# A change to a kernel

A Trainium2 kernel in raw Bass. Each change is traced through the code before it is run; then its result is given, and at the end why.

## The inputs

From the reference program:

~~~python
D_MODEL = 1024
BATCH = 1
SEQ = 256
DEPTH = 1
GRID_W = 64
CTX_LEN = 256
N_HEADS = 4
D_KEY = D_MODEL // 2
D_VAL = D_MODEL
HEAD_K = D_KEY // N_HEADS
HEAD_V = D_VAL // N_HEADS
DECAY_RANK = 16
DECAY_TAU = 16.0
CHUNK = 64
D_CONV = D_MODEL
CONV_W = 3
D_FF = ((-(-8 * D_MODEL // 3)) + 255) // 256 * 256
EPS = 1e-6
IN_SPLITS = (D_KEY, D_KEY, D_VAL, D_VAL, 2 * DECAY_RANK, D_CONV, D_CONV, D_CONV, D_MODEL, D_MODEL)
N_IN = sum(IN_SPLITS)
Q_BLOCK = 128
D_FF_2 = 2816
FFN_RES_WEIGHT = 0.5
ADA_SUBLAYERS = 3
ADA_WIDTH = ADA_SUBLAYERS * 3 * D_MODEL
MLA_HEADS = 8
MLA_Q_RANK = 256
MLA_KV_RANK = 128
MLA_NOPE = 64
MLA_ROPE = 32
MLA_V = 64
ROPE_THETA = 10000.0
CA_HEADS = 8
CA_HEAD_DIM = 64
CA_LEFT_CHUNKS = 8
CA_BAND = CA_LEFT_CHUNKS + 1
MAX_REL_DIST = 256
CA_WIDTH = CA_HEADS * CA_HEAD_DIM
MLA_OUT_WIDTH = MLA_HEADS * MLA_V
W_IN_COLS = MLA_Q_RANK + MLA_KV_RANK + MLA_ROPE + 3 * CA_WIDTH + 2 * D_MODEL
NEG_INF = -1e30
_drawn_inputs = setup_inputs
def setup_inputs(seed=0):
    out = dict(first_inputs(seed))
    for name, value in second_inputs(seed + 1).items():
        if name != "x":
            out[name + "_2"] = value
    return out
def setup_inputs(seed=0):
    import zlib
    import numpy as np
    out = dict(_drawn_inputs(seed))
    spreads = {}
    factors = {'ctx': 2.909,
     'c_ctx': 4.092,
     'b_ada': 4.261,
     'g_mix': 6.292,
     'w_dec_up': 3.168,
     'b_dec': 38.377,
     'g_head': 64.0,
     'g_ffn': 29.118,
     'g_final': 2.794,
     'mla_q_norm_2': 8.0,
     'mla_kv_norm_2': 3.252,
     'rel_bias_2': 4.617,
     'ffn2_norm_2': 3.999}
    for name, (base, spread) in spreads.items():
        noise = np.random.default_rng([zlib.crc32(name.encode()), seed]).standard_normal(out[name].shape)
        drawn = base * np.exp(spread * noise) if base else spread * noise
        out[name] = __import__('jax').numpy.asarray(drawn.astype(out[name].dtype))
    for name, factor in factors.items():
        out[name] = (out[name] * factor).astype(out[name].dtype)
    return out
~~~

## The kernel

This version passes the check below. Parts that the changes do not touch are left out, as marked.

~~~python
import math
from contextlib import ExitStack
import concourse.bass as bass
from concourse import mybir
F32 = mybir.dt.float32
F32R = mybir.dt.float32r
U32 = mybir.dt.uint32
I32 = mybir.dt.int32
ALU = mybir.AluOpType
ACT = mybir.ActivationFunctionType
AX = mybir.AxisListType
P = 128
D = 1024
T = 256
TT = T // P
KD = D // P
EPS = 1e-6
H1, HK, HV = 4, 128, 256
RANK = 16
CH = 64
NC = T // CH
DFF = 2816
NF = DFF // 256
H2 = 8
NOPE, ROPE, VD = 64, 32, 64
HR = ROPE // 2
QH = NOPE + ROPE
NEG = -1e30
QR, KVR = 256, 128
UC = 256
# ... lines 31 to 41 left out
N1, N2, NFF = len(P1), len(P2), 3 * NF
BASE_P1 = 0
BASE_FFN = [N1, N1 + NFF, N1 + 2 * NFF + N2]
# ... lines 45 to 47 left out
GLA_U0, GLA_U1 = P1.index(("cb", 0)), P1.index(("conv_out", 3))
TOKEN_MAJOR = ("v", "g", "mix_out", "ql", "kl", "cv", "out2")
def unit_banks(base, plan):
    banks, held, before = [], {}, []
# ... lines 52 to 54 left out
        elif kind in DUAL:
            b = [4, 5] if n % 2 == 0 else [6, 7]
        elif kind in ("uq", "ukv"):
            b = [0, 1, 2, 3]
        elif kind in ("bra", "brb"):
# ... lines 60 to 83 left out
for _kind in ("mla", "ca"):
    JOBS += [(_kind, 0, (0, 2, 4, 6)), (_kind, 0, (1, 3, 5, 7))]
    JOBS += [(_kind, 1, hs) for hs in ((0, 2), (1, 3), (4, 6), (5, 7))]
NJ = len(JOBS)
ADA = []
for _blk, _col in ((0, 2), (0, 3), (0, 4), (1, 0), (1, 1),
                   (0, 5), (1, 2), (1, 3), (1, 4), (1, 5),
                   (1, 6), (1, 7), (1, 8)):
# ... lines 92 to 97 stand in the diff
NORM_UNITS = {2: (4, 8), 3: (12, 16), 4: (28, 32), 5: (40, 44)}
VEC = {"g_mix": 0, "g_ffn": 8, "ffn1_norm_2": 16, "mix_norm_2": 24, "ffn2_norm_2": 32,
# ... lines 100 to 107 stand in the diff
        def sb(name, shape, dt=F32):
            return ctx.enter_context(nc.sbuf_tensor(name, shape, dt))
        def sem(name):
            return ctx.enter_context(nc.semaphore(name))
        X = sb("X", [P, TT, D])
# ... lines 113 to 115 left out
        ada_raw = sb("ada_raw", [P, KD, UC])
# ... lines 117 to 145 left out
        c3 = cols(KD, 3)
        shift = cols(2, KD)
        scale = cols(2, KD)
        ss = cols(16)
        rstd = cols(16)
        oss = cols(8)
        orstd = cols(8)
# ... lines 153 to 157 left out
        acc = at(0, 20 * UC)
# ... lines 159 to 168 left out
        on = v_l
        v_c = at3(32, TT, D)
        sigb = at3(32, KD, T)
        qT1 = at3(40, H1, T)
        kT1 = at3(44, H1, T)
        siga = at3(40, KD, T)
        kTc = at3(48, H1, T)
        Bc = at(52, 512)
        Dm = at(54, 512)
        q_in = at(56, 512)
        k_in = at(58, 512)
        k_out = at(60, 512)
        q_out = at(62, 512)
# ... lines 182 to 213 left out
        k_ctx = at(64, 512)
        cav = at3(68, TT, 512)
        U = at(72, 2048)
# ... lines 217 to 240 left out
        act_chain = sem("act_chain")
        dve_chain = sem("dve_chain")
# ... lines 243 to 248 stand in the diff
        vec_in = sem("vec_in")
        x_in = [sem("x_in0"), sem("x_in1")]
# ... lines 251 to 272 left out
        hlo_done = sem("hlo_done")
        zd_mm = sem("zd_mm")
        z_abs = sem("z_abs")
        z_log = sem("z_log")
        z_min = sem("z_min")
        la_done = sem("la_done")
        scan_done = sem("scan_done")
        ex_done = sem("ex_done")
        kc_done = sem("kc_done")
        dm_done = sem("dm_done")
        eq_done = sem("eq_done")
        qk_done = sem("qk_done")
# ... lines 285 to 292 left out
        osq_done = sem("osq_done")
        orstd_done = sem("orstd_done")
# ... lines 295 to 344 left out
        evac_sem = {"act": act_evac, "dve": dve_evac}
        def ring(u):
# ... lines 347 to 352 stand in the diff
            return a * i + b
        def feed_forward_steps(eng, f, step):
            first = 1
            if f == 0:
                for i in range(1, 4):
                    step(i, i)
                first = 4
            end = NF - 1 if f < 2 else NF - 4
            with eng.Fori(0, (end - first) // 3) as j:
                for m in range(3):
                    step((j, first + m), first + m)
            for i in range(end, NF - 1):
                step(i, i)
        def cview(w, c0, n=UC):
            return w.rearrange("(k p) n -> p k n", p=P)[:, :, c0:c0 + n]
        def unit_source(kind, n):
            w1, w2 = a["w_in"][0], a["w_in_2"][0]
            first = {"dd": (w1, DD0), "k": (w1, K0), "v": (w1, V0), "q": (w1, Q0), "g": (w1, G0), "cb": (w1, CB0),
# ... lines 371 to 393 left out
        def _(sp):
            def load_unit(u, kind, n):
                src, k, w = unit_source(kind, n)
                if u >= RING:
                    sp.wait_ge(lo_ready, u - RING + 1)
                dst = raw[ring(u)][:, 0:k * w].rearrange("p (k w) -> p k w", k=k)
# ... lines 400 to 406 stand in the diff
                u0 = BASE_FFN[f]
                w_in = w_in.rearrange("(k p) n -> p k n", p=P)
                w_out = w_out.rearrange("(k p) n -> p k n", p=P)
                def load(u, i, src, k):
                    sp.wait_ge(lo_ready, lin(3, i, u - RING + 1))
# ... lines 412 to 417 left out
                def step(i, m):
                    load(u0 + 2, i, w_in[:, :, piece(UC, i, UC, UC)], KD)
                    load(u0 + 3, i, w_in[:, :, piece(UC, i, DFF + UC, UC)], KD)
                    load(u0 + 4, i, w_out[:, piece(2, i, 0, 2), :], 2)
                    if f < 2:
# ... lines 423 to 429 stand in the diff
                step(0, 0)
                feed_forward_steps(sp, f, step)
                load(u0 + 3 * NF - 1, 0, w_out[:, 2 * (NF - 1):2 * NF, :], 2)
            for s, name in enumerate(("c", "c_ctx", "c_2")):
                src = a[name] if name == "c_ctx" else a[name].rearrange("o n -> (o n)")
                sp.dma_start(craw[:, s, :], src.rearrange("(p k) -> p k", k=KD)).then_inc(c_in, 16)
            for j in range(8):
                if j == 2:
                    for name, r0 in VEC.items():
                        v = a[name]
                        n = math.prod(v.shape) // P
                        src = bass.AP(tensor=v.tensor, offset=0, ap=[[P, n], [1, P]])
                        sp.dma_start(vrows[r0:r0 + n, :], src).then_inc(vec_in, 16)
                    for name, r0, n in (("b_ada", 0, 48), ("b_ada_2", 48, 72)):
                        src = bass.AP(tensor=a[name].tensor, offset=0, ap=[[P, n], [1, P]])
                        sp.dma_start(brows[r0:r0 + n, :], src).then_inc(vec_in, 16)
                sp.dma_start(ada0[j], a["w_ada"][0].rearrange("(p k) n -> p k n", k=KD)[:, :, UC * j:UC * j + UC])\
                    .then_inc(start_ada[j], 16)
                if j == 3:
                    sp.dma_start(ctxX, a["ctx"].rearrange(tok, p=P)).then_inc(x_in[0], 16)
# ... lines 450 to 460 stand in the diff
            if stop >= 2:
                load_ffn(0)
                sp.wait_ge(x_ready, 2)
                for q, name in enumerate(("g_final", "final_norm_2")):
                    if q == 0:
                        sp.dma_start(finrow[q], a[name].partition_broadcast(P)).then_inc(fin_in, 16)
                rb = a["rel_bias_2"]
                sp.dma_start(U, bass.AP(tensor=rb.tensor, offset=129 * H2, ap=[[H2, P], [1, T * H2]])).then_inc(u_in, 16)
                sp.dma_start(posi.bitcast(I32), a["positions_2"].rearrange("o (t p) -> p (o t)", p=P),
                             allow_slow_non_contiguous=True).then_inc(pos_in, 16)
            if stop >= 3:
                load_ffn(1)
# ... lines 473 to 483 stand in the diff
                sp.dma_start(finrow[1], a["final_norm_2"].partition_broadcast(P)).then_inc(fin_in, 16)
# ... lines 485 to 488 left out
            for t in range(TT):
                if stop >= 5:
                    sp.wait_ge(out_done, t + 1)
                    sp.dma_start(yv[:, t, :], XN[:, t, :]).then_inc(stored, 16)
                else:
                    sp.wait_ge(x_ready, 2 * stop)
                    sp.dma_start(yv[:, t, :], X[:, t, :]).then_inc(stored, 16)
            sp.wait_ge(stored, 32)
# ... lines 497 to 510 left out
        def gla_pass(g):
            d, p = divmod(g, 2)
            return d, p, [c if d == 0 else NC - 1 - c for c in range(NC)]
        def pair3(v):
            return v.rearrange("p (h t) -> p h t", h=2)
        @block.gpsimd
        def _(pool):
            n_chain = [0]
            def link(ins):
                n_chain[0] += 1
                ins.then_inc(pool_chain, 1)
                pool.wait_ge(pool_chain, n_chain[0])
            def root(dst, src, width):
                link(nc.gpsimd.tensor_scalar(dst, src, 1.0 / width, EPS, ALU.mult, ALU.add))
                return nc.gpsimd.tensor_tensor(dst, dst, mhalf[:, 0:dst.shape[1]], ALU.pow)
# ... lines 526 to 529 left out
            def norm(n):
                for t in range(TT):
                    c = 2 * n + t
                    pool.wait_ge(sq_done, c + 1)
                    root(rstd[:, c:c + 1], ss[:, c:c + 1], D).then_inc(rstd_done, 1)
            def full_norm(q):
                for t in range(TT):
# ... lines 537 to 542 stand in the diff
                                    pattern=[[-1, P]], channel_multiplier=1).then_inc(ident_done, 1)
            norm(0)
# ... lines 545 to 554 left out
            link(nc.gpsimd.affine_select(out=causal[0][:, CH:P], in_=causal[0][:, CH:P], compare_op=ALU.is_ge,
                                         fill=0.0, base=-CH, pattern=[[0, CH]], channel_multiplier=1))
            link(nc.gpsimd.affine_select(out=causal[1][:, 0:CH], in_=causal[1][:, 0:CH], compare_op=ALU.is_ge,
                                         fill=0.0, base=CH - 1, pattern=[[0, CH]], channel_multiplier=-1))
# ... lines 559 to 578 stand in the diff
            pool.wait_ge(on_done, 8)
            gate_bias(0)
            for n in range(4):
                pool.wait_ge(act_evac, EV1[P1.index(("gb", n))][1])
                y = yT[:, 2 * n:2 * n + 2, :]
# ... lines 584 to 592 left out
                    ins = nc.gpsimd.memset(inv[:, f:f + 1], float(10000.0 ** (-2.0 * f / ROPE)))
                ins.then_inc(inv_done, 1)
# ... lines 595 to 603 stand in the diff
                full_norm(1)
        @block.scalar
        def _(act):
            n_chain = [0]
            def link(ins):
                n_chain[0] += 1
                ins.then_inc(act_chain, 1)
                act.wait_ge(act_chain, n_chain[0])
            def run(o, i, f=ACT.Copy, **kw):
                return nc.scalar.activation(o, i, f, **kw)
            def split(u, i=0):
# ... lines 615 to 617 left out
                if not isinstance(i, int) or u + 3 * i >= RING:
                    act.wait_ge(unit_used, lin(3, i, u - RING + 1))
                run(whi[ring(u)][:], raw[ring(u)][:]).then_inc(hi_ready, 1)
            def squares(n):
                for t in range(TT):
# ... lines 623 to 628 left out
                    src = (ctxX if n == 0 else X)[:, t, :]
                    run(junk, src, ACT.Square, accum_out=ss[:, 2 * n + t:2 * n + t + 1]).then_inc(sq_done, 1)
            def modulate(n):
# ... lines 632 to 634 left out
                for b in range(5):
                    g = 4 * n + b
                    if b < 4:
                        act.wait_ge(tr_done, g + 1)
                        for kk in range(2):
                            k = 2 * b + kk
                            ins = run(h[:, k, :], bank[norm_bank(n, b)][:, kk * T:kk * T + T], ACT.Identity,
                                      bias=shift[:, s, k:k + 1], scale=scale[:, s, k:k + 1])
# ... lines 643 to 646 left out
            def evac1(u):
                kind, n = P1[u]
                eng, count = EV1[u]
# ... lines 650 to 656 left out
                elif kind == "k":
                    run(kT1[:, two, :], b3[0])
                    run(kTc[:, two, :], b3[1]).then_inc(act_evac, 1)
                elif kind == "v":
                    run(v_l[:, :, UC * n:UC * n + UC], b3[0])
                    run(v_c[:, :, UC * n:UC * n + UC], b3[1]).then_inc(act_evac, 1)
                elif kind == "q":
                    run(qT1[:, two, :], b3[0], scale=float(HK) ** -0.5).then_inc(act_evac, 1)
# ... lines 665 to 686 left out
            def gla(slot):
# ... lines 688 to 690 left out
                d, p, order = gla_pass(g)
                if r == 0:
                    for s, E in ((0, k_ctx), (1, k_out)):
                        act.wait_ge(zd_mm, 2 * g + s + 1)
                        for h in range(2):
                            col = VEC["b_dec"] + H1 * d + 2 * p + h
# ... lines 697 to 724 stand in the diff
            def head_squares():
                act.wait_ge(o_mm, 1)
                for t in range(TT):
# ... lines 728 to 732 left out
                    ins.then_inc(osq_done, 1)
            def ffn(f):
                u0, n0 = BASE_FFN[f], NF * f
                def silu(i, u, b):
                    act.wait_ge(unit_used, lin(3, i, u + 1))
                    run(sF, bank[b][:], ACT.Silu).then_inc(silu_done, 1)
                def high(i, m):
                    act.wait_ge(prod_done, lin(1, i, n0 + 1))
                    run(hidden_part(B_hi, m), hF).then_inc(fhi_done, 1)
                def step(i, m):
                    silu(i, u0, 4) if m else silu(0, u0 + 1, 0)
                    split(u0 + 3, i)
                    high(i, m)
                    split(u0 + 4, i)
                    split(u0 + 5, i)
# ... lines 748 to 754 left out
            def second():
# ... lines 756 to 759 left out
                def evac2(n2):
# ... lines 761 to 784 left out
                    if kind == "ukv":
                        for t in range(TT):
                            for x in range(2):
                                src = bank[2 * t + x][:].rearrange("p (h d) -> p h d", h=4)
                                run(kf[:, t, 4 * x:4 * x + 4, 0:NOPE], src[:, :, 0:NOPE])
                                dst = vm[:, t, 4 * x * VD:(4 * x + 4) * VD].rearrange("p (h d) -> p h d", h=4)
# ... lines 791 to 799 left out
                for n2 in range(N2):
# ... lines 801 to 813 left out
                    for half in range(2):
                        g = head_group(n2, half)
                        if g is not None:
                            act.wait_ge(qk_tr, g + 1)
                            dst = (qT2 if g < 4 else kT2)[0:QH, 2 * (g % 4):2 * (g % 4) + 2, :]
                            run(dst, bank[6 + g % 2][0:QH, :].rearrange("p (h t) -> p h t", h=2)).then_inc(qk_sb, 1)
                        slot = job_slot(n2, half)
                        if slot is not None and slot < NJ:
                            j = slot
                            kind, t, heads = JOBS[j]
                            K = P * (t + 1)
# ... lines 825 to 898 left out
        def _(pe):
# ... lines 900 to 923 left out
            def norm(n):
                src = norm_source(n)
                for t in range(TT):
                    pe.wait_ge(xn_done, 2 * n + t + 1)
                    for b in range(4):
# ... lines 929 to 934 left out
                        for kk in range(2):
                            k = 2 * b + kk
                            c = T * kk + P * t
                            ins = nc.tensor.transpose(bank[norm_bank(n, b)][:, c:c + P], src[:, t, P * k:P * k + P],
                                                      ident)
                        if t == TT - 1:
# ... lines 941 to 947 stand in the diff
                    ins = mm(bank[6 + x][:], ones[:], acc[:, c:c + 512], True, True)
                ins.then_inc(gr_mm, 1)
# ... lines 950 to 956 stand in the diff
                            ins = mm(bank[b][:, KD * x + k:KD * x + k + 1], acc[:, c:c + P], one, True, True)
                    ins.then_inc(as_mm, 1)
            def wait_banks(u, before, ev):
                for v in before:
                    eng, count = ev[v]
                    pe.wait_ge(evac_sem[eng], count)
            def gla(slot):
# ... lines 964 to 968 left out
                d, p, order = gla_pass(g)
# ... lines 970 to 981 left out
                if r == 3:
                    for s, src in ((0, pair3(k_ctx)), (1, pair3(k_out))):
# ... lines 984 to 990 stand in the diff
                                ins = nc.tensor.transpose(bank[6 + s][:, c:c + P], src[:, h, P * t:P * t + P], ident)
                        ins.then_inc(kt_tr, 1)
                if r == 4:
                    pe.wait_ge(kt_sb, 2 * g + 1)
                    for h in range(2):
                        c = HV * (2 * p + h)
                        for t in range(TT):
                            ins = mm(bank[6][:, HV * h:HV * h + HV], k_tokc[:, t, h, :], v_c[:, t, c:c + HV],
# ... lines 999 to 1004 stand in the diff
                                js = CH * c + CH // 2 * x
                                i0, ni = (CH * c, CH) if x == d else (js, CH // 2)
                                r0, c0 = js % P, P * (2 * (c // 2) + h) + i0 % P
                                ins = mm(bank[7][r0:r0 + CH // 2, c0:c0 + ni], k3[:, h, js:js + CH // 2],
# ... lines 1009 to 1019 left out
            def scan_step(g, n):
                d, p, order = gla_pass(g)
# ... lines 1022 to 1027 stand in the diff
                             S[n % 2][:, h, :], False, True, skip_group_check=True)
                if g == 3 and n == 3:
# ... lines 1030 to 1036 left out
            def ffn(f):
                u0, n0 = BASE_FFN[f], NF * f
                def up(u, i, b, parts=None):
                    pe.wait_ge(lo_ready, lin(3, i, u + 1))
# ... lines 1041 to 1044 left out
                def down(u, i, m, first, last):
                    pe.wait_ge(lo_ready, lin(3, i, u + 1))
                    pe.wait_ge(flo_done, lin(1, i, n0 + 1))
# ... lines 1048 to 1061 left out
                def step(i, m):
                    pe.wait_ge(prod_done, lin(1, i, n0 + 1))
                    up(u0 + 2, i, 4)
                    up(u0 + 3, i, 5)
                    down(u0 + 4, i, m, False, False)
# ... lines 1067 to 1070 left out
                pe.wait_ge(prod_done, n0 + 1)
# ... lines 1072 to 1075 left out
            def second():
                def job(slot):
                    if slot < NJ:
                        kind, t, heads = JOBS[slot]
                        K = P * (t + 1)
# ... lines 1081 to 1236 left out
            for u, (kind, n) in enumerate(P1):
# ... lines 1238 to 1250 left out
                for half in range(2):
                    w0 = None
                    first = {"conv_out": (vlo_done, 0), "gla_out": (onlo_done, 0), "mix_out": (mglo_done, 0)}
# ... lines 1254 to 1286 left out
        def _(dve):
            n_chain = [0]
            def link(ins):
                n_chain[0] += 1
                ins.then_inc(dve_chain, 1)
                dve.wait_ge(dve_chain, n_chain[0])
            def tt(o, x, y, op):
                return nc.vector.tensor_tensor(o, x, y, op)
# ... lines 1295 to 1302 left out
            def split(u, i=0):
                if isinstance(i, int) and u + 3 * i >= LIMIT:
                    return
                dve.wait_ge(hi_ready, lin(3, i, u + 1))
                rest(wlo[ring(u)][:], raw[ring(u)][:], whi[ring(u)][:]).then_inc(lo_ready, 1)
            def adapt(n, i, dst, blk):
                s = 0 if blk == 0 else 2
# ... lines 1310 to 1316 stand in the diff
                    ins.then_inc(ada_mac, 1)
            def columns(n, b, gain, bias0, src):
                dve.wait_ge(as_mm, max(1, n))
                for s in src:
# ... lines 1321 to 1335 left out
            def norm(n):
                src, dst = (ctxX if n == 0 else X), norm_source(n)
                for t in range(TT):
                    c = 2 * n + t
                    dve.wait_ge(rstd_done, c + 1)
                    ts(dst[:, t, :], src[:, t, :], rstd[:, c:c + 1], None, ALU.mult).then_inc(xn_done, 1)
            def norm_low(n):
                h, (hi, lo) = norm_fp32(n), norm_dest(n)
                for b in range(4):
                    dve.wait_ge(hhi_done, 4 * n + b + 1)
                    k = slice(2 * b, 2 * b + 2)
                    rest(lo[:, k, :], h[:, k, :], hi[:, k, :]).then_inc(hlo_done, 1)
            def evac1(u):
# ... lines 1349 to 1352 left out
                if kind == "ch":
# ... lines 1354 to 1374 left out
                    tt(uS, cbS, yS, ALU.mult).then_inc(v_done, 1)
# ... lines 1376 to 1378 left out
                elif kind == "g":
# ... lines 1380 to 1387 left out
                    tt(o, o, T1.rearrange("p (t d) -> p t d", t=TT), ALU.mult).then_inc(gt_done, 1)
# ... lines 1389 to 1392 left out
                elif kind == "gla_out":
                    T = (T0, T1)[n % 2]
                    T3 = T.rearrange("p (m t) -> p m t", m=2)
                    dve.wait_ge(unit_used, u + 1)
                    tt(T3, b3, siga[:, two, :], ALU.mult).then_inc(dve_evac, 1)
                    dve.wait_ge(dve_evac, EV1[u][1])
                    dve.wait_ge(yb_done, n + 1)
                    tt(T3, T3, yT[:, two, :], ALU.add).then_inc(mg_done, 1)
# ... lines 1401 to 1404 left out
            def residual(u, n, b, count, old):
                T = (T0, T1)[n % 2].rearrange("p (t d) -> p t d", t=TT)
# ... lines 1407 to 1411 left out
                tt(T, bank[b][:].rearrange("p (t d) -> p t d", t=TT), g, ALU.mult).then_inc(dve_evac, 1)
# ... lines 1413 to 1417 left out
            def gla(slot):
                g, r = divmod(slot, 8)
                if g >= 4:
                    return
                d, p, order = gla_pass(g)
# ... lines 1423 to 1434 stand in the diff
                        if s == 0:
                            M3, R3 = pair3(M), pair3(Dm)
                            for h in range(2):
# ... lines 1438 to 1440 left out
                                else:
                                    ins = nc.vector.tensor_tensor_scan(R3[:, h, :], ones256, M3[:, h, :], 0.0,
                                                                       ALU.mult, ALU.add)
                        elif d == 0:
                            ins = nc.vector.tensor_tensor_scan(Bc, msk64, M, 0.0, ALU.mult, ALU.add)
# ... lines 1446 to 1461 stand in the diff
                    dve.wait_ge(sc_mm, g + 1)
                    m = causal[d].bitcast(U32).unsqueeze(1).to_broadcast([P, 4, P])
                    s4 = scT.rearrange("p a b c -> p (a b) c")
                    if p == 0:
                        link(nc.vector.memset(scT.rearrange("p a b c -> p (a b c)"), 0.0))
                    nc.vector.copy_predicated(s4, m, bank[7][:].rearrange("p (a c) -> p a c", a=4))\
                        .then_inc(sc_ready, 1)
# ... lines 1469 to 1474 stand in the diff
                        j = NC * h + c
                        ins = stt(S[(n + 1) % 2][:, h, :], S[n % 2][:, h, :], decay[:, j:j + 1],
                                  bank[6 + c % 2][:, HV * h:HV * h + HV], ALU.mult, ALU.add)
                    ins.then_inc(s_ready, 1)
            def norm_heads():
                dve.wait_ge(gh_in, 16)
                for t in range(TT):
                    dve.wait_ge(orstd_done, t + 1)
                    for h in range(H1):
                        stt(on[:, t, HV * h:HV * h + HV], bank[2 * t + h // 2][:, HV * (h % 2):HV * (h % 2) + HV],
                            orstd[:, 4 * t + h:4 * t + h + 1], ghb, ALU.mult, ALU.mult).then_inc(on_done, 1)
            def ffn(f):
                u0, n0 = BASE_FFN[f], NF * f
                def product(i, b):
                    dve.wait_ge(silu_done, lin(1, i, n0 + 1))
                    if i != 0 or n0:
                        dve.wait_ge(flo_done, lin(1, i, n0))
                    tt(hF, sF, bank[b][:], ALU.mult).then_inc(prod_done, 1)
                def low(i, m):
                    dve.wait_ge(fhi_done, lin(1, i, n0 + 1))
                    rest(hidden_part(B_lo, m), hF, hidden_part(B_hi, m)).then_inc(flo_done, 1)
                def step(i, m):
                    product(i, 5 if m else 1)
                    split(u0 + 3, i)
                    low(i, m)
                    split(u0 + 4, i)
                    if f < 2:
                        n1 = NADA1 + NADAF * f
                        if isinstance(i, int):
                            dst = acc[:, UC * (NADAF * f + i):UC * (NADAF * f + i) + UC]
                        else:
                            dst = acc[:, bass.ds(lin(UC, i, UC * NADAF * f), UC)]
                        adapt(n1, i, dst, ADA[n1 + m][0])
                    split(u0 + 5, i)
                split(u0 + 2)
                step(0, 0)
                feed_forward_steps(dve, f, step)
                product(NF - 1, 5)
                split(u0 + 3 * NF)
# ... lines 1514 to 1520 left out
                for t in range(TT):
                    if t == 0:
                        dve.wait_ge(half_down, f + 1)
                    else:
                        dve.wait_ge(unit_used, u0 + 3 * NF)
# ... lines 1526 to 1550 left out
            def second():
# ... lines 1552 to 1615 left out
                def job(j):
# ... lines 1617 to 1625 left out
                    else:
                        bias = U.rearrange("p (k h) -> p h k", h=H2)[:, heads[0]:heads[0] + 2 * nh - 1:2, 0:K][:, :, ::-1]
# ... lines 1628 to 1649 left out
                for n2 in range(N2):
# ... lines 1651 to 1677 left out
                        merge_low(1, 1)
                    if P2[n2] == ("out2", 0):
# ... lines 1680 to 1689 stand in the diff
            split(0)
            split(1)
# ... lines 1692 to 1695 left out
            for u in range(N1):
# ... lines 1697 to 1702 left out
                if u == GLA_U1 + 1:
                    norm_heads()
                if P1[u] == ("gla_out", 0):
# ... lines 1706 to 1714 stand in the diff
                norm_low(2)
                ffn(0)
# ... lines 1717 to 1730 left out
def turn_parts():
    left, parts = 2 * math.pi, []
    for _ in range(4):
        e = math.floor(math.log2(left))
        step = 2.0 ** (e - 7)
# ... lines 1736 to 1760 left out
~~~

## The check

Each version is built for the chip and then run in the instruction-level simulator with its race detector on. The run must end, and the outputs must be finite and agree with the reference within bounds. A version can fail by a data race, a semaphore race, a deadlock, NaN or inf, wrong values, a read of memory that it has not written, or a refusal by the build. The simulator fills memory that was never written with NaN and refuses most reads of bytes that still belong to an earlier tile.

## Change 1, to the kernel above

~~~diff
--- before.py
+++ after.py
@@ -92,6 +92,7 @@
     ADA += [(_blk, _col * D + 256 * n) for n in range(4)]
 NADA1, NADAF = 20, 10
 ADA_P2 = NADA1 + 2 * NADAF
+NADA2 = len(ADA) - ADA_P2
 def ada_pos(n):
     return n if n < NADA1 else (n - NADA1) % 20
 GATE_UNITS = [0, 20, 24, 36, 48]
@@ -100,8 +101,7 @@
        "b_dec": 40, "w_conv": 48, "mla_q_norm_2": 72, "mla_kv_norm_2": 74}
 NVEC = 75
 BROWS = 48 + 72
-ADA1_STEP = {2 * n + 3: n for n in range(NADA1)}
-ADA2_STEP = {2 * n + 1: n for n in range(12)}
+ADA1_LOAD = [n + 3 if n < 6 else 9 + (4 * (n - 6)) // 3 for n in range(NADA1)]
 def build(nc, a, out, stop=9):
     LIMIT = {1: N1 + 2, 2: N1 + NFF + 2, 3: BASE_P2 + 2, 4: BASE_P2 + N2 + 2}.get(stop, UNITS)
     with ExitStack() as ctx:
@@ -243,6 +243,7 @@
         pool_chain = sem("pool_chain")
         ada_landed = sem("ada_landed")
         ada_mac = sem("ada_mac")
+        ada_mac_p = sem("ada_mac_p")
         start_ada = [sem(f"start_ada{j}") for j in range(8)]
         c_in = sem("c_in")
         c_silu = sem("c_silu")
@@ -347,6 +348,10 @@
             return u % RING
         def landings(u, i=0):
             return lin(16, i, 16 * (u // RING + 1))
+        def ada_order(n):
+            return n if n < NADA1 else n - NADA1 if n < ADA_P2 else n - 2 * NADAF
+        def ada_done(n):
+            return ada_mac if NADA1 <= n < ADA_P2 else ada_mac_p, KD * (ada_order(n) + 1)
         def lin(a, i, b):
             if isinstance(i, tuple):
                 return i[0] * (3 * a) + (a * i[1] + b)
@@ -400,7 +405,7 @@
                 sp.dma_start(dst, src).then_inc(landed[ring(u)], 16)
             def load_ada(n):
                 if n:
-                    sp.wait_ge(ada_mac, KD * n)
+                    sp.wait_ge(*ada_done(n - 1))
                 sp.dma_start(ada_raw[:], ada_source(n)).then_inc(ada_landed, 16)
             def load_ffn(f):
                 w_in, w_out = ffn_w[f]
@@ -423,7 +428,10 @@
                         n0 = NADA1 + NADAF * f
                         blk, c0 = ADA[n0 + m]
                         w = (a["w_ada"] if blk == 0 else a["w_ada_2"])[0].rearrange("(p k) n -> p k n", k=KD)
-                        sp.wait_ge(ada_mac, lin(KD, i, KD * n0))
+                        if n0 == NADA1 and m == 0:
+                            sp.wait_ge(*ada_done(n0 - 1))
+                        else:
+                            sp.wait_ge(ada_mac, lin(KD, i, KD * ada_order(n0)))
                         sp.dma_start(ada_raw[:], w[:, :, piece(UC, i, c0 - UC * m, UC)]).then_inc(ada_landed, 16)
                 load(u0, 0, w_in[:, :, 0:UC], KD)
                 load(u0 + 1, 0, w_in[:, :, DFF:DFF + UC], KD)
@@ -450,11 +458,10 @@
                     sp.dma_start(X[:], a["x"].rearrange(tok, p=P)).then_inc(x_in[1], 16)
             for u, (kind, n) in enumerate(P1):
                 load_unit(u, kind, n)
-                if u == 3:
+                if u == ADA1_LOAD[0]:
                     sp.wait_ge(as_mm, 1)
-                    load_ada(0)
-                if u >= 8 and u % 2 == 0 and (u - 6) // 2 < NADA1:
-                    load_ada((u - 6) // 2)
+                if u in ADA1_LOAD:
+                    load_ada(ADA1_LOAD.index(u))
                 if (kind, n) == ("gla_out", 0):
                     sp.wait_ge(on_done, 8)
                     sp.dma_start(Xr, a["x"].rearrange(tok, p=P)).then_inc(xr_in, 16)
@@ -473,11 +480,8 @@
             if stop >= 4:
                 for n2, (kind, n) in enumerate(P2):
                     load_unit(BASE_P2 + n2, kind, n)
-                    if n2 == 0:
-                        load_ada(ADA_P2)
-                    if n2 >= 6 and n2 % 2 == 0 and (n2 - 4) // 2 < 11:
-                        load_ada(ADA_P2 + (n2 - 4) // 2)
-                load_ada(ADA_P2 + 11)
+                    if n2 % 2 == 0 and n2 // 2 < NADA2:
+                        load_ada(ADA_P2 + n2 // 2)
             if stop >= 5:
                 load_ffn(2)
                 sp.wait_ge(x_ready, 8)
@@ -537,6 +541,20 @@
                     c = 12 + 2 * q + t
                     pool.wait_ge(fsq_done, 2 * q + t + 1)
                     root(rstd[:, c:c + 1], ss[:, c:c + 1], D).then_inc(frs_done, 1)
+            def adapt(n):
+                s = 0 if ADA[n][0] == 0 else 2
+                dst = acc[:, UC * ada_pos(n):UC * ada_pos(n) + UC]
+                pool.wait_ge(ada_landed, 16 * (n + 1))
+                k0 = KD * ada_order(n)
+                for k in range(KD):
+                    c = c3[:, k, s:s + 1]
+                    if k:
+                        pool.wait_ge(ada_mac_p, k0 + k)
+                        ins = nc.gpsimd.scalar_tensor_tensor(out=dst, in0=ada_raw[:, k, :], scalar=c, in1=dst,
+                                                             op0=ALU.mult, op1=ALU.add)
+                    else:
+                        ins = nc.gpsimd.tensor_scalar(dst, ada_raw[:, k, :], c, None, ALU.mult)
+                    ins.then_inc(ada_mac_p, 1)
             nc.gpsimd.memset(mhalf, -0.5)
             link(nc.gpsimd.memset(ident, 0.0))
             nc.gpsimd.affine_select(out=ident, in_=ident, compare_op=ALU.not_equal, fill=1.0, base=0,
@@ -559,20 +577,18 @@
             nc.gpsimd.memset(msk64.rearrange("p (c j) -> p c j", j=CH)[:, :, 0:1], 0.0).then_inc(consts, 1)
             pool.dma_start(ghb, a["g_head"][0].partition_broadcast(P)).then_inc(gh_in, 16)
             pool.dma_start(wdec, a["w_dec_up"][0].rearrange("d r n -> r d n")).then_inc(dec_in, 16)
-            for g in range(4):
-                d, p, order = gla_pass(g)
-                kc3, EX = kTc[:, 2 * p:2 * p + 2, :], pair3(k_ctx)
-                pool.wait_ge(ex_done, g + 1)
-                lo, edge = (slice(0, T - 1), slice(T - 1, T)) if d == 0 else (slice(1, T), slice(0, 1))
-                nc.gpsimd.tensor_tensor(EX[:, :, lo], EX[:, :, lo], kc3[:, :, lo], ALU.mult)
-                nc.gpsimd.tensor_copy(EX[:, :, edge], kc3[:, :, edge]).then_inc(kc_done, 1)
-                pool.wait_ge(eq_done, 2 * g + 1)
-                for dst, src in ((q_in, qT1), (k_in, kT1), (q_out, qT1)):
-                    ins = nc.gpsimd.tensor_tensor(pair3(dst), pair3(dst), src[:, 2 * p:2 * p + 2, :], ALU.mult)
-                ins.then_inc(qk_done, 1)
-                pool.wait_ge(eq_done, 2 * g + 2)
-                nc.gpsimd.tensor_tensor(pair3(k_out), pair3(k_out), kT1[:, 2 * p:2 * p + 2, :], ALU.mult)\
-                    .then_inc(qk_done, 1)
+            for u in range(N1):
+                if GLA_U0 <= u <= GLA_U1 and (u - GLA_U0) % 4 == 0:
+                    g = (u - GLA_U0) // 4
+                    p = g % 2
+                    for x, dsts in enumerate((((k_out, kT1),), ((k_in, kT1), (q_in, qT1)), ((q_out, qT1),))):
+                        pool.wait_ge(eq_done, 3 * g + x + 1)
+                        for dst, src in dsts:
+                            ins = nc.gpsimd.tensor_tensor(pair3(dst), pair3(dst), src[:, 2 * p:2 * p + 2, :], ALU.mult)
+                        ins.then_inc(qk_done, 1)
+                for n in range(NADA1):
+                    if ADA1_LOAD[n] == u + 1:
+                        adapt(n)
             for t in range(TT):
                 pool.wait_ge(osq_done, t + 1)
                 root(orstd[:, 4 * t:4 * t + 4], oss[:, 4 * t:4 * t + 4], HV).then_inc(orstd_done, 1)
@@ -595,9 +611,12 @@
             if stop >= 4:
                 norm(4)
                 gate_bias(3)
+                adapt(ADA_P2)
                 for j, w in ((0, QR), (1, KVR)):
                     pool.wait_ge(act_evac, EV2[j][1])
                     root(rs2[:, 2 * j:2 * j + 2], ss2[:, 2 * j:2 * j + 2], w).then_inc(lat_rs, 1)
+                for n in range(1, NADA2):
+                    adapt(ADA_P2 + n)
             if stop >= 5:
                 norm(5)
                 gate_bias(4)
@@ -697,28 +716,28 @@
                             ins = run(E[:, T * h:T * h + T], bank[6 + s][:, T * h:T * h + T], ACT.Abs,
                                       bias=vec[:, col:col + 1])
                         ins.then_inc(z_abs, 1)
-                        act.wait_ge(z_abs, 2 * g + s + 1)
-                        link(run(E, E, ACT.Exp, scale=-1.0))
-                        run(E, E, ACT.Ln, bias=1.0).then_inc(z_log, 1)
+                    act.wait_ge(z_abs, 2 * g + 2)
+                    run(k_ctx, k_ctx, ACT.Exp, scale=-1.0)
+                    link(run(k_out, k_out, ACT.Exp, scale=-1.0))
+                    run(k_ctx, k_ctx, ACT.Ln, bias=1.0).then_inc(z_log, 1)
+                    run(k_out, k_out, ACT.Ln, bias=1.0).then_inc(z_log, 1)
                 if r == 1:
                     act.wait_ge(scan_done, 2 * g + 1)
                     R, E = pair3(Dm), pair3(k_ctx)
                     lo, hi = slice(0, T - 1), slice(1, T)
                     run(E[:, :, lo] if d == 0 else E[:, :, hi], R[:, :, hi] if d == 0 else R[:, :, lo], ACT.Exp,
                         scale=1.0 / 16).then_inc(ex_done, 1)
-                    act.wait_ge(scan_done, 2 * g + 2)
+                    act.wait_ge(dm_done, 2 * g + 1)
+                    run(k_out, k_out, ACT.Exp, scale=1.0 / 16).then_inc(eq_done, 1)
+                    act.wait_ge(dm_done, 2 * g + 2)
+                    link(run(k_in, q_in, ACT.Exp, scale=-1.0 / 16))
+                    run(q_in, q_in, ACT.Exp, scale=1.0 / 16).then_inc(eq_done, 1)
                     last = CH - 1 if d == 0 else 0
                     B4 = Bc.rearrange("p (c j) -> p c j", j=CH)
                     run(decay.unsqueeze(2), B4[:, :, last:last + 1], ACT.Exp, scale=1.0 / 16)
-                    run(q_out, Bc, ACT.Exp, scale=1.0 / 16)
-                    act.wait_ge(dm_done, 2 * g + 1)
-                    run(q_in, Dm, ACT.Exp, scale=1.0 / 16)
-                    run(k_in, Dm, ACT.Exp, scale=-1.0 / 16).then_inc(eq_done, 1)
-                if r == 2:
-                    act.wait_ge(dm_done, 2 * g + 2)
-                    run(k_out, Dm, ACT.Exp, scale=1.0 / 16).then_inc(eq_done, 1)
+                    run(q_out, Bc, ACT.Exp, scale=1.0 / 16).then_inc(eq_done, 1)
                 if r == 3:
-                    act.wait_ge(eq_done, 2 * g + 2)
+                    act.wait_ge(ex_done, g + 1)
                     for s, dst in ((0, k_tokc), (1, k_tok)):
                         act.wait_ge(kt_tr, 2 * g + s + 1)
                         run(dst.rearrange("p a b c -> p (a b c)"), bank[6 + s][:]).then_inc(kt_sb, 1)
@@ -941,7 +960,7 @@
                             ins.then_inc(tr_done, 1)
             def gate_and_columns(r, n, b, free=None):
                 g0 = GATE_UNITS[r]
-                pe.wait_ge(ada_mac, KD * (g0 + 4))
+                pe.wait_ge(*ada_done(g0 + 3))
                 pe.wait_ge(gr_in, 16 * (r + 1))
                 for x in range(2):
                     c = UC * ada_pos(g0) + 512 * x
@@ -950,7 +969,7 @@
                 if n is not None:
                     if free:
                         pe.wait_ge(*free)
-                    pe.wait_ge(ada_mac, KD * (NORM_UNITS[n][1] + 4))
+                    pe.wait_ge(*ada_done(NORM_UNITS[n][1] + 3))
                     for x in range(2):
                         for k in range(KD):
                             c = UC * ada_pos(NORM_UNITS[n][x]) + P * k
@@ -984,7 +1003,7 @@
                         if s == 0:
                             pe.wait_ge(kc_done, g + 1)
                         else:
-                            pe.wait_ge(qk_done, 2 * g + 2)
+                            pe.wait_ge(qk_done, 3 * g + 1)
                         for t in range(TT):
                             for h in range(2):
                                 c = P * (2 * t + h)
@@ -999,6 +1018,7 @@
                                      t == 0, t == TT - 1)
                     ins.then_inc(s0_mm, 1)
                     pe.wait_ge(kt_sb, 2 * g + 2)
+                    pe.wait_ge(qk_done, 3 * g + 2)
                     for h in range(2):
                         for c in range(NC):
                             for x in range(2):
@@ -1022,6 +1042,8 @@
                 c = order[n]
                 t, off = c // 2, CH * (c % 2)
                 rows = slice(off, off + CH)
+                if n == 0:
+                    pe.wait_ge(qk_done, 3 * g + 3)
                 pe.wait_ge(s_ready, 4 * g + n + 1)
                 for h in range(2):
                     ins = mm(bank[2 * t + p][rows, HV * h:HV * h + HV], pair3(q_out)[:, h, CH * c:CH * c + CH],
@@ -1310,7 +1332,7 @@
                 dve.wait_ge(ada_landed, lin(16, i, 16 * (n + 1)))
                 for k in range(KD):
                     if k:
-                        dve.wait_ge(ada_mac, lin(KD, i, KD * n + k))
+                        dve.wait_ge(ada_mac, lin(KD, i, KD * ada_order(n) + k))
                         ins = stt(dst, ada_raw[:, k, :], c3[:, k, s:s + 1], dst, ALU.mult, ALU.add)
                     else:
                         ins = ts(dst, ada_raw[:, k, :], c3[:, k, s:s + 1], None, ALU.mult)
@@ -1423,12 +1445,13 @@
                 if slot == 0:
                     dve.wait_ge(consts, 1)
                 if r == 0:
-                    for s, M, E in ((0, k_in, k_ctx), (1, q_out, k_out)):
+                    for s, M in ((0, k_in), (1, q_out)):
                         dve.wait_ge(z_abs, 2 * g + s + 1)
                         for h in range(2):
                             col = VEC["b_dec"] + H1 * d + 2 * p + h
                             ts(M[:, T * h:T * h + T], bank[6 + s][:, T * h:T * h + T], vec[:, col:col + 1], 0.0,
                                ALU.add, ALU.min).then_inc(z_min, 1)
+                    for s, M, E in ((0, k_in, k_ctx), (1, q_out, k_out)):
                         dve.wait_ge(z_min, 4 * g + 2 * s + 2)
                         dve.wait_ge(z_log, 2 * g + s + 1)
                         link(tt(M, M, E, ALU.subtract))
@@ -1446,16 +1469,17 @@
                         else:
                             ins = nc.vector.tensor_tensor_scan(Bc[:, ::-1], msk64, M[:, ::-1], 0.0, ALU.mult, ALU.add)
                         ins.then_inc(scan_done, 1)
-                if r in (1, 2):
-                    B3, D3 = (v.rearrange("p (c j) -> p c j", j=CH) for v in (Bc, Dm))
+                    B3, K3, D3 = (v.rearrange("p (c j) -> p c j", j=CH) for v in (Bc, k_out, q_in))
                     mid, last = (CH // 2 - 1, CH - 1) if d == 0 else (CH // 2, 0)
+                    dve.wait_ge(scan_done, 2 * g + 2)
+                    tt(K3, B3[:, :, last:last + 1].to_broadcast([P, 8, CH]), B3, ALU.subtract).then_inc(dm_done, 1)
+                    tt(D3, B3, B3[:, :, mid:mid + 1].to_broadcast([P, 8, CH]), ALU.subtract).then_inc(dm_done, 1)
                 if r == 1:
-                    dve.wait_ge(scan_done, 2 * g + 2)
                     dve.wait_ge(ex_done, g + 1)
-                    tt(D3, B3, B3[:, :, mid:mid + 1].to_broadcast([P, 8, CH]), ALU.subtract).then_inc(dm_done, 1)
-                if r == 2:
-                    dve.wait_ge(eq_done, 2 * g + 1)
-                    tt(D3, B3[:, :, last:last + 1].to_broadcast([P, 8, CH]), B3, ALU.subtract).then_inc(dm_done, 1)
+                    kc3, EX = kTc[:, 2 * p:2 * p + 2, :], pair3(k_ctx)
+                    lo, edge = (slice(0, T - 1), slice(T - 1, T)) if d == 0 else (slice(1, T), slice(0, 1))
+                    tt(EX[:, :, lo], EX[:, :, lo], kc3[:, :, lo], ALU.mult)
+                    nc.vector.tensor_copy(EX[:, :, edge], kc3[:, :, edge]).then_inc(kc_done, 1)
                 if r == 4:
                     dve.wait_ge(s0_mm, g + 1)
                     nc.vector.tensor_copy(S[0].rearrange("p h d -> p (h d)"), bank[6][:]).then_inc(s_ready, 1)
@@ -1469,6 +1493,8 @@
                 if r >= 5:
                     n = r - 5
                     c = order[n]
+                    if n == 0:
+                        dve.wait_ge(eq_done, 3 * g + 3)
                     dve.wait_ge(kv_mm, 3 * g + n + 1)
                     dve.wait_ge(s_ready, 4 * g + n + 1)
                     for h in range(2):
@@ -1680,10 +1706,6 @@
                         gate_row(3)
                         columns(5, 0, VEC["ffn2_norm_2"], bias_col(5), (0,))
                         dve.wait_ge(gr_done, 4)
-                    if n2 in ADA2_STEP:
-                        n = ADA_P2 + ADA2_STEP[n2]
-                        p = UC * ada_pos(n)
-                        adapt(n, 0, acc[:, p:p + UC], ADA[n][0])
                 evac2(N2 - 1)
             norm(0)
             norm(1)
@@ -1706,9 +1728,6 @@
                     gate_row(0)
                     columns(2, 3, VEC["g_ffn"], bias_col(2), (0,))
                     dve.wait_ge(gr_done, 1)
-                if u in ADA1_STEP:
-                    n = ADA1_STEP[u]
-                    adapt(n, 0, acc[:, UC * n:UC * n + UC], ADA[n][0])
             evac1(N1 - 1)
             if stop >= 2:
                 norm(2)
~~~

### Trace

1. Hunks in order.
   - `NADA2` is `len(ADA) - ADA_P2` = 52 - 40 = 12. `ADA1_LOAD` replaces the two step maps.
   - A semaphore `ada_mac_p` and the helpers `ada_order` and `ada_done` are added.
   - On SP, `load_ada`, the FFN ada wait, the P1 load places and the P2 load places change.
   - On Pool, `adapt` is new, writing `acc` from `ada_raw` and `c3`. The GLA loop becomes a loop over units, with three multiply groups and `qk_done` 3 per g. P2 adapts are added.
   - On ACT, GLA r=0 batches Exp/Ln, r=1 holds all exponentials, and `eq_done` is 3 per g.
   - On PE, the ada waits go through `ada_done`, and the `qk_done` waits become 3g+1, 3g+2, 3g+3.
   - On DVE, adapt counts use `ada_order`. The differences move to r=0 and land in `k_out` and `q_in`. The `k_ctx` multiply moves to DVE. A wait on `eq_done` 3g+3 is added, and the P1/P2 adapts are removed.

2. Ada counters. Units 0..19 have order 0..19 on Pool, units 20..39 have order 0..19 on DVE, and units 40..51 have order 20..31 on Pool. So `ada_done(19)` is (`ada_mac_p`, 160), `ada_done(39)` is (`ada_mac`, 160), and `ada_done(51)` is (`ada_mac_p`, 256) = 32·8. Each semaphore has one incrementing engine. `ada_landed` keeps its global count 16(n+1), because SP still issues all loads in unit order and waits out the preceding unit. Closed.

3. FFN loads. For f=0, m=0 SP waits `ada_done(19)`, which is Pool's last read of `ada_raw`. For f=0, i=1 it waits `ada_mac` 8. For f=1, i=0, `ada_order(30)` = 10 gives 80, and i=9 gives 152. In the rolled loop m starts at 4 or 1, never 0, so the Python branch cannot be taken wrongly. DVE's inner wait `KD * ada_order(n) + k` agrees. Closed.

4. PE gates. Units 0, 20, 24, 36 and 48 wait on the last of four units, each group inside one engine's range. `NORM_UNITS` (4,8), (12,16), (28,32) and (40,44) also stay in one range each, so a wait on the later unit covers the earlier one. Closed by the range bounds 20 and 40.

5. Does Pool overwrite `acc` while PE reads it? In P2, units 40..51 take positions 0..11. Position 0 held unit 20, for gate 1. `adapt(ADA_P2)` follows `norm(4)`, which waits `sq_done` for the residual stream after FFN 1. Positions 8..11 held norm 4's columns. They are rewritten by units 48..51, after Pool waited `act_evac` at `EV2[1]`, which needs the modulated activations and so those columns. Gate 3's positions 16..19 are untouched. Whether some early P1 buffer shares `acc` is in left-out lines.

6. Who orders `c3` and the first P1 `acc` write for Pool? SP does `sp.wait_ge(as_mm, 1)` before `load_ada(0)`, and Pool waits `ada_landed` 16. The columns behind `as_mm` 1 were made from the initial adapt, which reads `c3`. Between k steps Pool waits `ada_mac_p` k0+k, so the accumulation is ordered. All operands are SBUF, so the ban on GpSimd touching PSUM (the Trainium skill, PSUM page) is kept. A [P,1] scalar with mult/add is ordinary work. The Trainium skill does not say that Pool refuses it.

7. Can SP and Pool deadlock in P1? `ADA1_LOAD` is 3..8, then 9, 10, 11, 13, 14, 15, 17, ..., 25, 26, all distinct. SP blocks after loading unit L = `ADA1_LOAD[n]`, waiting for unit n-1. Pool does that at loop index `ADA1_LOAD[n-1]` - 1 ≤ L-2. Any GLA group Pool meets before it therefore belongs to a unit ≤ L-2. The engines begin with `split(0)`, `split(1)`, so work at L-2 needs about unit L staged, which is loaded. Group g needs only r=0 and r=1, both slots of unit `GLA_U0`+4g. At the end, unit 18's load is at 25, so its adapt is at u=24; unit 19's is at u=25. No cycle appears.

8. Does Pool's GLA loop run exactly four groups? It does if the span `GLA_U0..GLA_U1` is 13 to 16 units. The plan is left out. Four passes of eight slots at two slots a unit make 16 units, which fits. A longer span would wait for `eq_done` 13.

9. GLA r=0. ACT writes Abs of bank 6 to `k_ctx` and of bank 7 to `k_out`. DVE reads bank 6 only after `z_abs` 2g+1 and bank 7 after 2g+2, so the two engines never share a bank. ACT waits `z_abs` 2g+2 with no return dependence on DVE, so there is no cycle. The `link` on the second Exp covers both Exps, since the ACT queue is strict FIFO and the later completion implies the earlier.

10. The moved differences. They come after the s loop, inside r=0, behind `dve.wait_ge(scan_done, 2 * g + 2)`. `k_out` as E was last read by the linked subtract. `q_in` was last read by PE in pass g-1, and DVE passed `sc_mm` g in r=4 of that pass. Pool's write of `q_in` precedes that through `qk_done`. Both are closed. Old occupants of `q_in` before g=0 are left out; its neighbours `k_in` and `q_out` were already written in r=0.

11. ACT r=1. `Dm` to `k_ctx` waits `scan_done` 2g+1. `k_out` in place waits `dm_done` 2g+1. `k_in` comes from `q_in` with scale -1/16, is linked, and then `q_in` is exponentiated in place with +1/16; the old signs are kept. `k_in` as M was consumed by the s=0 scan before `dm_done`. `q_out` as M was consumed by the s=1 scan. `decay` precedes the third `eq_done`, and DVE waits 3g+3 before its first use at r=5. Values agree with the old formulas.

12. Consumers. Pool multiplies `k_out` at 3g+1, `k_in` and `q_in` at 3g+2, and `q_out` at 3g+3. PE transposes `k_out` after `qk_done` 3g+1, scores after 3g+2, and reads `q_out` after 3g+3. The last wait stands at n=0, and later n follow on the same queue. Bank 7 is refilled by transposes only after DVE's reads, through the `dm_done` chain.

13. The `k_ctx` product on DVE waits `ex_done` g+1; its edge column is copied separately. `kTc` was written by ACT earlier than that Exp. PE waits `kc_done` g+1. ACT's next Abs into `k_ctx` or `k_out` follows its own `kt_tr` 2g+2 wait.

14. ACT r=3 now waits `ex_done` g+1 instead of `eq_done`. If `k_tokc` shares `Dm`, the only remaining reader of `Dm` is the Exp counted by `ex_done`. The declaration is left out. `Bc` is rewritten only after DVE passed `eq_done` 3g+3, which includes ACT's last read of it.

15. P2 liveness. SP loads unit 41 after P2 unit 2 and unit 42 after P2 unit 4. Pool needs P2 units 0 and 1 evacuated before 41, and by the time SP waits for 41, P2 units 0..4 are loaded. Unit 51 loads at n2=22, and the old code's load at n2=24 shows the plan is long enough. PE's wait for unit 47 comes with a load at n2=14, before the `out2` work. Closed.

16. Weighing. No printed line gives a fault. The riskiest new access is Pool's write of `acc`, no longer in DVE's program order. It is closed by `as_mm` through `ada_landed` in P1 and by `norm(4)` and `act_evac` in P2. Remaining doubt is the unseen overlays and the unit span. The forecast is a pass.

Verdict before the run: it passes the check (chance of passing: 72 in 100).

### Result

The version was refused by the build.

~~~text
ValueError: I-740: Engine Pool is invalid for TensorScalarPtr instruction. Must be DVE. A scalar_tensor_tensor runs only on the Vector engine (DVE), and the compiler refuses the program. Use nc.vector.scalar_tensor_tensor
  line 1777, in kernel: build(nc, args, out, STOP)
  line 520, in build: @block.gpsimd
  line 591, in _: adapt(n)
  line 553, in adapt: ins = nc.gpsimd.scalar_tensor_tensor(out=dst, in0=ada_raw[:, k, :], scalar=c, in1=dst,
~~~

## Trying a fix

The build refuses `nc.gpsimd.scalar_tensor_tensor` at line 553: that instruction may run only on DVE. The change's new Pool `adapt`, reached from line 591, takes its `else` branch at k = 0, which calls `tensor_scalar` with the same `c`, and meets the refused call at k = 1. So the [P, 1] scalar is not what was refused; the fused multiply and add is. The repair has to supply the same sum on Pool for k = 1 to 7. A `tensor_scalar` multiply can overwrite the landed row `ada_raw[:, k, :]`, and a `tensor_tensor` add can then put it into `dst`. That needs no scratch space. Moving the work back to DVE would undo the change. No other printed Pool line makes the refused call.

~~~diff
--- before.py
+++ after.py
@@ -551,6 +551,6 @@
                     if k:
                         pool.wait_ge(ada_mac_p, k0 + k)
-                        ins = nc.gpsimd.scalar_tensor_tensor(out=dst, in0=ada_raw[:, k, :], scalar=c, in1=dst,
-                                                             op0=ALU.mult, op1=ALU.add)
+                        link(nc.gpsimd.tensor_scalar(ada_raw[:, k, :], ada_raw[:, k, :], c, None, ALU.mult))
+                        ins = nc.gpsimd.tensor_tensor(dst, dst, ada_raw[:, k, :], ALU.add)
                     else:
                         ins = nc.gpsimd.tensor_scalar(dst, ada_raw[:, k, :], c, None, ALU.mult)
~~~

Both replacement forms are already accepted on Pool. `link` orders each product before its add, and only the add increments `ada_mac_p`, so a unit still gives 8 counts. SP reloads `ada_raw` after the eighth, which follows every in-place write. The new risk is a data race or deadlock that the refusal hid, since the run never reached simulation: Pool's unit loop and the unprinted buffer overlays remain unproved. Separate rounding should stay within bounds. A pass is more likely than not. Chance of passing: 73 in 100.

The patched version failed with a data race.

~~~text
RaceCondition: Single-core race (core 0)
WRITE(arena) without proper synchronization with prior op READ(arena) which is DVE instruction #13, but this WRITE is only synchronized with DVE instructions through #5.
Prior Instruction I-10475 : DVE TensorTensor wait:S[hhi_done]>=1 out=[dt.float32r@B_lo_set:[[2048, 128], [1, 512]]] in=[dt.float32@arena_set:[[22272, 128], [1, 512]], dt.float32@B_hi_set:[[2048, 128], [1, 512]]] op=AluOpType.subtract  update:S[hlo_done]++1
[cut]
~~~

### A second try, on top of the first

The build refusal is gone; the first repair held, and a race that it hid now shows. The prior read is DVE #13, a `norm_low` subtract waiting for `hhi_done` 1, so it is `norm_low(0)` at b = 0. The message is cut before it names the write. That write is likely Pool's `adapt(0)` into `acc`, with norm 0's float32 `h` on the same arena bytes. `as_mm` 1 and `ada_landed` 16 let Pool start without covering that read, where the removed DVE adapts came later in one queue. Pool has to wait until `norm_low(0)` and `norm_low(1)` have ended: 4 each, `hlo_done` 8. Norm 4 may lie on the same bytes before `adapt(ADA_P2)`, so P2 units wait for 4 * 5 = 20. Inside `adapt`, one wait serves both.

~~~diff
--- before.py
+++ after.py
@@ -545,4 +545,5 @@
                 s = 0 if ADA[n][0] == 0 else 2
                 dst = acc[:, UC * ada_pos(n):UC * ada_pos(n) + UC]
+                pool.wait_ge(hlo_done, 8 if n < NADA1 else 20)
                 pool.wait_ge(ada_landed, 16 * (n + 1))
                 k0 = KD * ada_order(n)
~~~

DVE alone increments `hlo_done`, in order, so 8 and 20 cover every `norm_low` read and, through `hhi_done` and `tr_done`, the transposes and scalings before them. Pool has already given those norms their `rstd`, so no cycle is expected. The risk left is another buffer in the arena under `acc`, used between the norms and the old, later adapt steps, or a race in the moved GLA work. Neither has been simulated yet, so the odds are moderate. Chance of passing: 62 in 100.

The patched version passed the check.

The pass confirms both cures: the Pool replacement is legal, and the waits close the reported race. The patched version was not run on a chip. Pool gives up overlap with `norm_low`. Step values 8 and 20 were not tested apart, and both rest on left-out overlays and calls. "cover every `norm_low` read" is too wide: 8 covers norms 0 and 1 and 20 covers norms 0 to 4, while norm 5 counts 21 to 24.

## Why change 1 failed

The rule that decides the refusal comes from the builder: a `scalar_tensor_tensor` belongs to the Vector engine alone. Before the change this arithmetic ran there, as `stt`.

The runs showed a second fault behind it. A write over bytes that another engine still reads needs a wait that covers that read. The old P1 adapts stood in the queue of `norm_low` itself, likely behind it and behind later waits of that engine that cover its reads, so an adapt needed no new wait. On Pool the first write into `acc` had only `c3`'s readiness, the landed load and `as_mm` behind it, and none of these says that DVE has finished with norm 0's `h`. That `acc` and `h` share those bytes is likely but not shown, since the placement is left out and the message is cut before it names the write; the pass with a wait on `hlo_done` supports it.

On a chip. The build refuses this version, so no program exists and nothing reaches a chip.

The trace in hindsight. Step 6 went wrong twice. "A [P,1] scalar with mult/add is ordinary work" checks the operands, not whether the instruction exists on that engine. The printed code gave a hint, not the rule: the old Pool lines use `tensor_scalar` with immediates, `tensor_tensor`, `tensor_copy`, `memset` and `affine_select`, while the fused form appears only as DVE's `stt`.

The same step took `as_mm` 1 as enough order for the first P1 write of `acc`. It orders that write after the columns were formed, not after `norm_low` read `h`. Step 5 had left open whether an early P1 buffer shares `acc`, and that was the right doubt.

In step 16, "No printed line gives a fault" is false, since the refused call is printed in the diff. Its claim that the write of `acc` is closed by `as_mm` through `ada_landed` in P1 is false as well: the run past the refusal raced, and the patched version passes with the added waits.

To carry over. When a change moves arithmetic from the Vector engine to Pool, check each instruction form for legality on Pool, not just its operands' memory: a `scalar_tensor_tensor` must stay on the Vector engine, while the patched version shows `tensor_scalar` and `tensor_tensor` accepted on Pool. Then replace by waits each order that the earlier waits in the old engine's queue already gave, above all against earlier reads of shared bytes.
